# A change to a kernel

A Trainium2 kernel in Tile. Each change is traced through the code before it is run; then its result is given, and at the end why.

## The inputs

From the reference program:

~~~python
D_MODEL = 1024
BATCH = 1
SEQ = 512
DEPTH = 2
N_A_LAYERS = DEPTH // 2
N_B_LAYERS = DEPTH - N_A_LAYERS
D_FF = 2816
GMLP_EXPAND = 6
D_GMLP = GMLP_EXPAND * D_MODEL
D_GATE = D_GMLP // 2
SGU_GROUPS = 8
SGU_GROUP_DIM = D_GATE // SGU_GROUPS
CHUNK = 128
N_HEADS = 8
HEAD_DIM = D_MODEL // N_HEADS // 2
V_DIM = 2 * HEAD_DIM
Q_WIDTH = N_HEADS * 2 * HEAD_DIM
K_WIDTH = N_HEADS * 2 * HEAD_DIM
KV_WIDTH = K_WIDTH + N_HEADS * V_DIM
Q_BLOCK = 128
RMS_EPS = 1e-6
LN_EPS = 1e-5
kernel_name = "yoco_gmlp_diffattn_macaron_trunk"
_drawn_inputs = setup_inputs
def setup_inputs(seed: int = 0) -> dict:
    key = jax.random.key(seed)
    ks = jax.random.split(key, 20)
    f32 = jnp.float32
    def nrm(k, shape, scale):
        return jax.random.normal(k, shape, f32) * scale
    return {
        "x": nrm(ks[0], (BATCH, SEQ, D_MODEL), 1.0),
        "norm_g": 1.0 + nrm(ks[1], (DEPTH, 3, D_MODEL), 0.02),
        "ffn_w_gate_up": nrm(ks[2], (DEPTH, 2, D_MODEL, 2 * D_FF), D_MODEL ** -0.5),
        "ffn_w_down": nrm(ks[3], (DEPTH, 2, D_FF, D_MODEL), D_FF ** -0.5),
        "a_w_in": nrm(ks[4], (N_A_LAYERS, D_MODEL, D_GMLP), D_MODEL ** -0.5),
        "a_b_in": nrm(ks[5], (N_A_LAYERS, D_GMLP), 0.02),
        "a_ln_g": 1.0 + nrm(ks[6], (N_A_LAYERS, D_GATE), 0.02),
        "a_ln_b": nrm(ks[7], (N_A_LAYERS, D_GATE), 0.02),
        "a_w_s": nrm(ks[8], (N_A_LAYERS, SGU_GROUPS, CHUNK, CHUNK), CHUNK ** -0.5),
        "a_b_s": 1.0 + nrm(ks[9], (N_A_LAYERS, SGU_GROUPS, CHUNK), 0.02),
        "a_w_out": nrm(ks[10], (N_A_LAYERS, D_GATE, D_MODEL), D_GATE ** -0.5),
        "a_b_out": nrm(ks[11], (N_A_LAYERS, D_MODEL), 0.02),
        "kv_norm_g": 1.0 + nrm(ks[12], (D_MODEL,), 0.02),
        "w_kv": nrm(ks[13], (D_MODEL, KV_WIDTH), D_MODEL ** -0.5),
        "b_w_q": nrm(ks[14], (N_B_LAYERS, D_MODEL, Q_WIDTH), D_MODEL ** -0.5),
        "b_lambda": nrm(ks[15], (N_B_LAYERS, 4, HEAD_DIM), 0.1),
        "b_subln_g": 1.0 + nrm(ks[16], (N_B_LAYERS, V_DIM), 0.02),
        "b_w_o": nrm(ks[17], (N_B_LAYERS, N_HEADS * V_DIM, D_MODEL), (N_HEADS * V_DIM) ** -0.5),
        "final_norm_g": 1.0 + nrm(ks[18], (D_MODEL,), 0.02),
    }
def setup_inputs(seed=0):
    import zlib
    import numpy as np
    out = dict(_drawn_inputs(seed))
    spreads = {}
    factors = {'a_b_in': 2.778,
     'a_ln_g': 7.807,
     'a_ln_b': 7.704,
     'a_b_s': 5.455,
     'kv_norm_g': 5.776,
     'b_subln_g': 27.375,
     'final_norm_g': 8.304,
     'a_b_out': 7.156}
    for name, (base, spread) in spreads.items():
        noise = np.random.default_rng([zlib.crc32(name.encode()), seed]).standard_normal(out[name].shape)
        drawn = base * np.exp(spread * noise) if base else spread * noise
        out[name] = __import__('jax').numpy.asarray(drawn.astype(out[name].dtype))
    for name, factor in factors.items():
        out[name] = (out[name] * factor).astype(out[name].dtype)
    return out
~~~

## The kernel

This version passes the check below. Parts that the changes do not touch are left out, as marked.

~~~python
import math
from contextlib import ExitStack
import concourse.bass as bass
import concourse.tile as tile
from concourse import mybir
from concourse.masks import make_identity
from concourse._compat import with_exitstack
F32 = mybir.dt.float32
F32R = mybir.dt.float32r
BF16 = mybir.dt.bfloat16
I32 = mybir.dt.int32
AF = mybir.ActivationFunctionType
ALU = mybir.AluOpType
AX = mybir.AxisListType
P = 128
T = 512
D = 1024
KD = D // P
NCH = T // P
DFF = 2816
NF = DFF // P
DG = 3072
NG = DG // P
GROUPS = 8
HEADS = 8
HD = 64
RMS_EPS = 1e-6
LN_EPS = 1e-5
LAMBDA_INIT = 0.8 - 0.6 * math.exp(-0.3)
FFN_SPLIT = (8, 8, 6)
NQ = NF // 2
H = T // 2
REGIONS = {"k": 16, "r0": 7, "r1": 7, "r2": 7, "r3": 3, "r4": 4}
PAD, SHIFT = 64, 8
X2A, X2B, X1A, XT3, XT1, XT2, XT4 = range(7)
MIX_SPLIT = (8, 8, 8)
C_GAIN = 0
C_BU = C_GAIN + 8 * KD
C_LNG = C_BU + NG
C_LNB = C_LNG + NG
C_BOUT = C_LNB + NG
C_SUB = C_BOUT + KD
NCOL = C_SUB + 1
G_KV, G_FIN = 6, 7
LAGS = (2, 3, 5)
HALF = (slice(0, HD), slice(HD, P))
@with_exitstack
def trunk(ctx: ExitStack, tc: tile.TileContext, ins, out: bass.AP):
    nc = tc.nc
    cp = ctx.enter_context(tc.tile_pool(name="cp", bufs=1))
    qp = ctx.enter_context(tc.tile_pool(name="qp", bufs=2))
    kp = ctx.enter_context(tc.tile_pool(name="kp", bufs=1, side="right"))
    sp = ctx.enter_context(tc.tile_pool(name="sp", bufs=2, side="right"))
    gp = ctx.enter_context(tc.tile_pool(name="gp", bufs=4))
    wp = ctx.enter_context(tc.tile_pool(name="wp", bufs=3))
    ps = ctx.enter_context(tc.tile_pool(name="ps", bufs=8, space=bass.MemoryType.PSUM))
    def region(tag, dtype=F32):
        return cp.tile([P, REGIONS[tag] * T + (PAD if tag != "k" else 0)], dtype, tag=tag, name=tag)
    def units(t, n=1, at=0, stop=None):
        stop = t.shape[1] // T if stop is None else stop
        return [t[:, i * T : (i + n) * T] for i in range(at, stop - n + 1, n)]
    class Ring:
        def __init__(self, places):
            self.places, self.i = places, 0
        def __call__(self):
            self.i += 1
            return self.places[self.i % len(self.places)]
    def stream_room():
        return [u for t in ("r1", "r2", "r3") for u in units(region(t, F32R))]
    class Pairs:
        def __init__(self):
            self.free = []
        def pair(self):
            return tuple(gp.tile([P, 2, T], F32R, tag=t, name=t) for t in ("gh", "gl"))
        def __call__(self):
            if not self.free:
                hi, lo = self.pair()
                self.free = [(hi[:, i, :], lo[:, i, :]) for i in range(2)]
            return self.free.pop(0)
    def bank(name):
        return ps.tile([P, T], F32, tag="ps", name=name)
    def phase(name, bufs):
        return tc.tile_pool(name=name, bufs=bufs, reuse_waits="tile")
    hT = []
    for k in range(KD):
        hT.append(cp.tile([P, T], F32, tag=f"h{k}", name=f"h{k}"))
    col = kp.tile([P, NCOL], F32, tag="col", name="col")
    nc.scalar.dma_start(out=col, in_=ins["cols"])
    ident = kp.tile([P, P], F32, tag="ident", name="ident")
    make_identity(nc, ident)
    ones = kp.tile([P, 1], F32, tag="ones", name="ones")
    nc.vector.memset(ones, 1.0)
    def gain(w, k):
        return col[:, C_GAIN + w * KD + k : C_GAIN + w * KD + k + 1]
    class Tiles:
        def __init__(self, tag, dtype, n):
            self.tag, self.dtype, self.n, self.own, self.more, self.i = tag, dtype, n, None, 0, 0
        def extend(self, pool, more):
            self.own, self.more, self.i = pool, more, 0
        def __call__(self):
            mine = self.i < self.n
            self.i = (self.i + 1) % (self.n + self.more)
            return (wp if mine else self.own).tile(
                [P, 2 * T], self.dtype, tag=self.tag, name=self.tag, bufs=self.n if mine else self.more
            )
    source, high, low = Tiles("src", F32, 4), Tiles("whi", F32R, 3), Tiles("wlo", F32R, 3)
    def extend(pool, sources, operands):
        source.extend(pool, sources)
        high.extend(pool, operands)
        low.extend(pool, operands)
    def operand(t, n=2 * T, engine=nc.vector):
        return split(t[:, 0:n], (high()[:, 0:n], low()[:, 0:n]), engine)
    def weights(src, kt, cols=P, count=2, place=None, engine=nc.vector):
        n = kt * cols
        pieces = []
        for s in range(count):
            t = source()
            nc.sync.dma_start(out=t[:, 0:n], in_=src[:, s * n : (s + 1) * n])
            hi, lo = split(t[:, 0:n], place(s), engine) if place else operand(t, n, engine)
            pieces.append(tuple(y.rearrange("p (k c) -> p k c", k=kt) for y in (hi, lo)))
        return pieces
    def split(src, to, engine=nc.vector):
        hi, lo = to
        nc.scalar.copy(out=hi, in_=src)
        engine.tensor_tensor(out=lo, in0=src, in1=hi.bitcast(F32), op=ALU.subtract)
        return hi, lo
    def mm3(o, w, x, start, stop):
        nc.tensor.matmul(o, w[0], x[0], start=start, stop=False)
        nc.tensor.matmul(o, w[0], x[1], start=False, stop=False)
        nc.tensor.matmul(o, w[1], x[0], start=False, stop=stop)
    def rsqrt(x, n, name, keep="ry"):
        y = sp.tile([P, n], F32, tag="ry", name=name, bufs=4)
        i = sp.tile([P, n], I32, tag="ri", name=name + "i")
        nc.vector.tensor_scalar(
            out=i, in0=x.bitcast(I32), scalar1=1, scalar2=None, op0=ALU.logical_shift_right
        )
        nc.vector.tensor_scalar(
            out=y.bitcast(I32), in0=i, scalar1=-1.0, scalar2=float(0x5F3759DF), op0=ALU.mult, op1=ALU.add
        )
        for step in range(3):
            a = sp.tile([P, n], F32, tag="ra", name=name + "a")
            nc.vector.tensor_tensor(out=a, in0=y, in1=y, op=ALU.mult)
            b = sp.tile([P, n], F32, tag="rb", name=name + "b")
            nc.vector.scalar_tensor_tensor(
                out=b, in0=a, scalar=-0.5, in1=x, op0=ALU.mult, op1=ALU.mult
            )
            z = sp.tile([P, n], F32, tag=keep if step == 2 else "ry", name=name + "z", bufs=4)
            nc.vector.scalar_tensor_tensor(
                out=z, in0=b, scalar=1.5, in1=y, op0=ALU.add, op1=ALU.mult
            )
            y = z
        return y
    class Norm:
        def __init__(self, tokens=slice(0, T), engine=nc.gpsimd, acc=None):
            self.tokens, self.engine = tokens, engine
            self.n = (tokens.stop - tokens.start) // P
            self.acc, self.room = None, acc
            self.rb = None
        def tile(self, tag, **kw):
            return qp.tile([P, T], F32, tag=tag, name=tag, **kw)[:, 0 : self.n * P]
        def add(self, k, sq=None):
            sq = self.tile("sq") if sq is None else sq
            nc.scalar.activation(out=sq, in_=hT[k][:, self.tokens], func=AF.Square)
            if self.acc is None:
                self.acc = self.room if self.room is not None else self.tile("rb", bufs=1)
                self.engine.tensor_copy(out=self.acc, in_=sq)
            else:
                self.engine.tensor_tensor(out=self.acc, in0=self.acc, in1=sq, op=ALU.add)
        def sums(self):
            cps = bank("nps")
            for n in range(self.n):
                nc.tensor.matmul(
                    cps[:, n : n + 1], self.acc[:, n * P : (n + 1) * P], ones, start=True, stop=True
                )
            ms = sp.tile([P, self.n], F32, tag="ms", name="ms")
            nc.vector.tensor_scalar(
                out=ms, in0=cps[:, 0 : self.n], scalar1=1.0 / D, scalar2=RMS_EPS, op0=ALU.mult, op1=ALU.add
            )
            self.rcol = rsqrt(ms, self.n, "nr", keep="rcol")
        def spread(self):
            rps = bank("rps")
            for n in range(self.n):
                nc.tensor.matmul(
                    rps[:, n * P : (n + 1) * P],
                    self.rcol[:, n : n + 1].broadcast_to([P, P]),
                    ident,
                    start=True,
                    stop=True,
                )
            self.rb = self.tile("rb", bufs=1)
            nc.scalar.copy(out=self.rb, in_=rps[:, 0 : self.n * P])
    def scaled(w, k, to):
        hi, lo = to
        nc.scalar.activation(out=hi, in_=hT[k], func=AF.Copy, scale=gain(w, k))
        nc.vector.scalar_tensor_tensor(
            out=lo, in0=hT[k], scalar=gain(w, k), in1=hi.bitcast(F32), op0=ALU.mult, op1=ALU.subtract
        )
        return hi, lo
    def seven(w, i, rooms):
        raw, sums = (y.rearrange("p (s t) -> p s t", s=4) for y in rooms[i % 2])
        for at, k in ((2, 2 * i), (0, 2 * i + 1)):
            nc.scalar.activation(
                out=raw[:, at : at + 2, :], in_=hT[k].rearrange("p (s t) -> p s t", s=2),
                func=AF.Copy, scale=gain(w, k),
            )
        x = []
        for tag, n in ((f"r{i}", 7),) if i < 3 else (("r3", 3), ("r4", 4)):
            t = region(tag, F32R)[:, SHIFT : SHIFT + n * T].rearrange("p (l s t) -> p l s t", l=2, s=n)
            x += [(t[:, :, at : at + m, :], m) for at, m in (((0, 3), (3, 4)) if n == 7 else ((0, n),))]
        nc.vector.tensor_tensor(
            out=sums[:, 0:2, :], in0=raw[:, 1:3, :], in1=raw[:, 3:4, :].broadcast_to([P, 2, H]), op=ALU.subtract
# ... lines 212 to 214 left out
        )
        nc.vector.tensor_tensor(out=sums[:, 3, :], in0=raw[:, 0, :], in1=sums[:, 2, :], op=ALU.add)
        for (t, _), src in zip(x, (raw[:, 0:3, :], sums)):
            hi, lo = t[:, 0], t[:, 1]
# ... lines 219 to 221 left out
    def project(piece, x, name):
        o = bank(name)
        hi, lo = piece
        for k in range(KD):
            mm3(o, (hi[:, k, :], lo[:, k, :]), x[k], k == 0, k == KD - 1)
        return o
    def project2(pieces, x, norm):
        first = norm.rb is None
        a = project(pieces[0], x, "pa")
        if first:
            norm.sums()
        b = project(pieces[1], x, "pb")
        if first:
            norm.spread()
        return a, b
    def contract(pieces_of, g, update, last):
        nk = len(g)
        for dp in range(KD // 2):
            pieces = pieces_of(dp)
            banks = [bank("dps") for _ in pieces]
            def part(s, ks):
                hi, lo = pieces[s]
                for k in ks:
                    mm3(banks[s], (hi[:, k, :], lo[:, k, :]), g[k], k == 0, k == nk - 1)
            if dp == 0:
                part(0, range(nk - 2))
                part(1, range(nk - 2))
            for s, o in enumerate(banks):
                d = 2 * dp + s
                part(s, (nk - 2, nk - 1) if dp == 0 else range(nk))
                update(d, o)
                if last is not None:
                    last(d)
    class Next:
        def __init__(self, w, rooms=None, at=stream_room):
            self.w, self.at, self.rooms, self.x = w, at, rooms, []
            self.norm = Norm() if rooms is None else Norm(engine=nc.vector)
        def __call__(self, d):
            self.prepare(d)
            self.norm.add(d)
        def prepare(self, d):
            if self.rooms is None:
                if d == 0:
                    self.at = self.at()
                self.x.append(scaled(self.w, d, self.at[2 * d : 2 * d + 2]))
            else:
                if d == 0:
                    self.rooms = self.rooms()
                if d % 2:
                    self.x.append(seven(self.w, d // 2, self.rooms))
    def spare():
        return [
            tuple(gp.tile([P, 2 * T], F32, tag=t, name="spare") for t in ("gh", "gl")) for _ in range(2)
        ]
    def spare_k():
        u = units(region("k"), 2)
        return [u[0:2], u[2:4]]
    pairs = Pairs()
    def ffn(f, nxt, after, between=None):
        x, norm = nxt.x, nxt.norm
# ... lines 282 to 284 left out
        with phase("wf", 1) as wf:
            extend(wf, 3, 1)
            def load(b):
                t = source()
                nc.sync.dma_start(out=t, in_=ins["gu"][f, b[0], b[1]])
                return t
            def plus(out, a, b):
                nc.vector.tensor_tensor(out=out, in0=a, in1=b, op=ALU.add)
            def product(o, w, slot, first=False, kps=range(KD // 2)):
                hi, lo = (y.rearrange("p (a k c) -> p a k c", a=2, k=KD // 2) for y in w)
                for kp in kps:
                    xh, xl = x[kp][slot]
                    for a in range(2):
                        for n, (l, r) in enumerate(((hi, xh), (hi, xl), (lo, xh))):
                            nc.tensor.matmul(
                                o[:, a * H : (a + 1) * H], l[:, a, kp, :], r,
                                start=first and kp == 0 and a == 0 and n == 0, stop=False,
                                skip_group_check=True,
                            )
            def copied(o):
                t = ring_s()
                nc.scalar.copy(out=t, in_=o)
                return t
            def half(t, i):
                return t.rearrange("p (a h t) -> p a h t", a=2, h=2)[:, :, i, :]
            def by_tile(t):
                return t.rearrange("p (a t) -> p a t", a=2)
            class Quad:
                def __init__(self, q):
                    self.t, self.u = ring_t(), ring_u()
                    self.q = q
                def load(self, *names):
                    for n in names:
                        setattr(self, n, load((self.q, ("a11", "a12", "s1", "a22").index(n))))
                def sums(self):
                    self.s3 = source()
                    plus(self.s3, self.s1, self.a11)
                    plus(self.s1, self.s1, self.a22)
                def banks(self):
                    self.ra, self.rb, self.rc, self.rd = (bank("r" + n) for n in "abcd")
                def begin(self):
                    self.load("a11", "a12")
                    self.banks()
                    self.w11, self.w12 = operand(self.a11), operand(self.a12)
# ... lines 329 to 352 left out
                def m1(self, kps=range(KD // 2)):
                    product(self.ra, self.w11, X1A, True, kps)
                def m2(self, kps=range(KD // 2)):
                    product(self.rb, self.w12, X2A, True, kps)
                def c11(self):
                    self.r1 = copied(self.ra)
                    nc.vector.tensor_tensor(
                        out=half(self.t, 0), in0=by_tile(self.rb), in1=by_tile(self.r1), op=ALU.add
                    )
                def more(self):
                    plus(self.a11, self.a11, self.s1)
                def m6(self):
                    product(self.ra, operand(self.a11), XT2)
                    self.r2 = copied(self.ra)
                    plus(self.a12, self.a12, self.a11)
                def m5(self, kps=range(KD // 2)):
                    product(self.rc, self.ws1, XT1, True, kps)
                def m7(self):
                    product(self.ra, operand(self.s3), XT3)
                def m4(self, kps=range(KD // 2)):
                    product(self.rd, self.w22, XT4, True, kps)
                def c2(self):
                    r3 = copied(self.ra)
                    nc.vector.scalar_tensor_tensor(
                        out=half(self.u, 1), in0=by_tile(self.rc), scalar=-1.0, in1=by_tile(r3),
                        op0=ALU.mult, op1=ALU.subtract,
                    )
                    self.r3 = r3
                def c21(self):
                    nc.vector.tensor_tensor(
                        out=half(self.u, 0), in0=by_tile(self.rd), in1=by_tile(self.r3), op=ALU.subtract
                    )
                def m3(self):
                    product(self.rc, operand(self.a12), X2B)
                    nc.vector.tensor_tensor(
                        out=half(self.t, 1), in0=by_tile(self.rc), in1=by_tile(self.r2), op=ALU.add
                    )
                def gated(self):
                    t, u = by_tile(self.t), by_tile(self.u)
                    nc.vector.tensor_tensor(
                        out=t, in0=t, in1=norm.rb[:, None, :].broadcast_to([P, 2, T]), op=ALU.mult
                    )
                    nc.scalar.activation(out=self.t, in_=self.t, func=AF.Silu)
                    nc.vector.tensor_tensor(out=u, in0=t, in1=u, op=ALU.mult)
                    hi, lo = pairs.pair()
                    split(self.u, tuple(y.rearrange("p a t -> p (a t)") for y in (hi, lo)))
                    return [(hi[:, i, :], lo[:, i, :]) for i in range(2)]
            def settle():
                if norm.rb is None:
                    norm.spread()
                if norm.rbh is None:
                    norm.rbh = wf.tile([P, T], F32, tag="rbh", name="rbh", bufs=1)
                    nc.scalar.activation(out=norm.rbh, in_=norm.rb, func=AF.Copy, scale=0.5)
            norm.rbh = None
            q = 0
            for gi, size in enumerate(FFN_SPLIT):
# ... lines 409 to 461 left out
                def update(d, o, tokens=slice(0, T)):
                    h = hT[d][:, tokens]
                    nc.vector.tensor_tensor(out=o, in0=o, in1=norm.rbh[:, tokens], op=ALU.mult)
                    nc.vector.tensor_tensor(out=h, in0=o, in1=h, op=ALU.add)
                def pieces_of(dp):
                    to = (lambda s: place(2 * dp + s)) if place else None
                    return weights(ins[f"dn{gi}"][f, dp], size, place=to)
                last = gi == len(FFN_SPLIT) - 1
                place = None
                if last and after is None:
                    rest = [region(t, F32R) for t in ("r0", "r1", "r2", "r3", "r4")]
                    n = size * P
                    spots = [t[:, i : i + n] for t in rest for i in range(SHIFT, t.shape[1] - n + 1, n)]
                    def place(d):
                        return spots.pop(0), spots.pop(0)
                    finish(pieces_of, g, update)
                else:
                    contract(pieces_of, g, update, after if last else None)
            extend(None, 0, 0)
    def finish(pieces_of, g, update):
# ... lines 482 to 488 left out
        def scale_out(norm):
            for d in range(KD):
                h = hT[d][:, norm.tokens]
                o = ring_o()
                if d % 3 == 1:
                    nc.scalar.activation(out=h, in_=h, func=AF.Copy, scale=gain(G_FIN, d))
                    nc.gpsimd.tensor_tensor(out=o, in0=h, in1=norm.rb, op=ALU.mult)
                else:
                    nc.vector.scalar_tensor_tensor(
                        out=o, in0=h, scalar=gain(G_FIN, d), in1=norm.rb, op0=ALU.mult, op1=ALU.mult
                    )
                nc.sync.dma_start(out=out[d * P : (d + 1) * P, norm.tokens], in_=o)
        before = None
        for half in range(2):
            tokens = slice(half * H, (half + 1) * H)
            norm = Norm(tokens, nc.vector, acc[:, tokens])
            for d, (hi, lo) in enumerate(pieces):
# ... lines 506 to 511 left out
                if before is not None and d == 3:
                    before.spread()
                    scale_out(before)
                norm.add(d)
            before = norm
        norm.sums()
        norm.spread()
        scale_out(norm)
    def mixer(nxt, after):
        with phase("mx", 1) as mp:
            rest = units(region("r0")) + units(region("r4"))
            v = units(region("k")) + rest[0:8]
            ring_1, ring_2 = Ring(rest[8:10]), Ring([rest[10], mp.tile([P, T], F32, tag="t2", name="t2")])
            wsT = mp.tile([P, GROUPS, P], F32, tag="wsT", name="wsT")
# ... lines 526 to 530 left out
            bsb = mp.tile([P, GROUPS, P], F32, tag="bsb", name="bsb")
# ... lines 532 to 534 left out
            square = mp.tile([P, P], F32, tag="square", name="square")
            nc.gpsimd.memset(square, 1.0)
            rsb = mp.tile([P, GROUPS, P], F32, tag="rsb", name="rsb")
            x, norm = nxt.x, nxt.norm
            stats = [mp.tile([P, 6, 6], F32, tag=f"st{n}", name=f"st{n}") for n in range(NCH)]
            for c in range(6):
                bv = mp.tile([P, T], F32, tag="bv", name="bv", bufs=2)
                nc.gpsimd.dma_start(out=bv, in_=ins["bv"][:, c * T : (c + 1) * T].broadcast_to([P, T]))
                acc = [bank("vps") for _ in range(NCH)]
                for kh in range(2):
                    for s, (hi, lo) in enumerate(weights(ins["wv"][c, kh], 2, T)):
                        if c == 0 and kh == 1 and s == 1:
                            norm.sums()
                            for i in range(2):
                                gs = slice(4 * i, 4 * i + 4)
                                rp = bank("rsps")
                                nc.tensor.matmul(
                                    rp, square, wsT[:, gs, :].rearrange("p g t -> p (g t)"), start=True, stop=True
                                )
                                nc.scalar.copy(out=rsb[:, gs, :].rearrange("p g t -> p (g t)"), in_=rp)
# ... lines 555 to 565 left out
                for n in range(NCH):
                    t1 = ring_1()
                    nc.vector.scalar_tensor_tensor(
                        out=t1, in0=acc[n], scalar=rcol[:, n : n + 1], in1=bv, op0=ALU.mult, op1=ALU.add
                    )
                    vs = v[c * NCH + n]
                    nc.scalar.activation(out=vs, in_=t1, func=AF.Gelu)
                    nc.vector.bn_stats(out=stats[n][:, c, :], in_=vs)
            mv = mp.tile([P, NCH, 2], F32, tag="mv", name="mv")
            for n in range(NCH):
                nc.vector.bn_aggr(out=mv[:, n, :], in_=stats[n])
            ve = sp.tile([P, NCH], F32, tag="ve", name="ve")
            nc.vector.tensor_scalar(out=ve, in0=mv[:, :, 1], scalar1=LN_EPS, scalar2=None, op0=ALU.add)
            r = rsqrt(ve, NCH, "lr", keep="lr")
            for c in range(6):
                for n in range(NCH):
                    vs = v[c * NCH + n]
                    (nc.gpsimd if c % 2 else nc.vector).tensor_scalar(
                        out=vs, in0=vs, scalar1=mv[:, n, 0:1], scalar2=r[:, n : n + 1],
                        op0=ALU.subtract, op1=ALU.mult,
                    )
            def spatial(ct, ups):
                t1 = ring_1()
                nc.vector.tensor_tensor(out=t1, in0=ups, in1=norm.rb, op=ALU.mult)
                nc.scalar.activation(out=t1, in_=t1, func=AF.Gelu, bias=col[:, C_BU + ct : C_BU + ct + 1])
                gr = ct // (NG // GROUPS)
                sps = bank("sps")
                for n in range(NCH):
                    nc.tensor.matmul(
                        sps[:, n * P : (n + 1) * P], v[ct // NCH * NCH + n][:, ct % NCH * P : (ct % NCH + 1) * P], wsT[:, gr, :],
                        start=True, stop=True,
                    )
                rt = mp.tile([P, P], F32, tag="rt", name="rt", bufs=2)
                nc.vector.scalar_tensor_tensor(
                    out=rt, in0=rsb[:, gr, :], scalar=col[:, C_LNB + ct : C_LNB + ct + 1],
                    in1=bsb[:, gr, :], op0=ALU.mult, op1=ALU.add,
                )
                s = ring_2().rearrange("p (n t) -> p n t", n=NCH)
                nc.vector.scalar_tensor_tensor(
                    out=s, in0=sps.rearrange("p (n t) -> p n t", n=NCH),
                    scalar=col[:, C_LNG + ct : C_LNG + ct + 1],
                    in1=rt[:, None, :].broadcast_to([P, NCH, P]), op0=ALU.mult, op1=ALU.add,
                )
                nc.vector.tensor_tensor(
                    out=t1, in0=t1, in1=s.rearrange("p n t -> p (n t)"), op=ALU.mult
                )
                return split(t1, pairs())
            ct = 0
            for gi, size in enumerate(MIX_SPLIT):
# ... lines 615 to 625 left out
                def update(d, o, lastg=lastg):
                    if lastg:
                        nc.vector.scalar_tensor_tensor(
                            out=hT[d], in0=o, scalar=col[:, C_BOUT + d : C_BOUT + d + 1], in1=hT[d],
                            op0=ALU.add, op1=ALU.add,
                        )
                    else:
                        nc.vector.tensor_tensor(out=hT[d], in0=o, in1=hT[d], op=ALU.add)
                contract(
                    lambda dp: weights(ins["wo_a"][gi, dp], size), g, update, after if lastg else None
                )
    def kv_proj(nxt, keys, values, between):
        x, norm = nxt.x, nxt.norm
        with phase("ks", 2) as ap:
            h = 0
            for dp in range(HEADS // 2):
                for o in project2(weights(ins["wk"][dp], KD), x, norm):
                    t1 = ap.tile([P, T], F32, tag="t1", name="t1")
                    nc.vector.tensor_tensor(out=t1, in0=o, in1=norm.rb, op=ALU.mult)
                    kt = ap.tile([P, 2, T], F32R, tag="kt", name="kt")
                    for c in range(2):
                        hs, ls = HALF[c], HALF[1 - c]
                        nc.scalar.copy(out=kt[hs, c, :], in_=t1[hs, :])
                        nc.vector.tensor_tensor(
                            out=kt[ls, c, :], in0=t1[hs, :], in1=kt[hs, c, :].bitcast(F32), op=ALU.subtract
                        )
                    nc.gpsimd.dma_start(out=keys[h], in_=kt)
                    h += 1
                between(dp)
            for c in range(2):
# ... lines 656 to 666 left out
                for n in range(NCH):
                    vt = ap.tile([P, T], F32, tag="vt", name="vt")
# ... lines 669 to 672 left out
    def attention(nxt, kk, vv, rest, after):
        with phase("at", 2) as ap:
            ring_1, ring_2 = Ring(rest[0:1]), Ring(rest[1:3])
            identb = ap.tile([P, P], BF16, tag="identb", name="identb", bufs=1)
            nc.vector.tensor_copy(out=identb, in_=ident)
            neg = ap.tile([P, P], BF16, tag="neg", name="neg", bufs=1)
            nc.gpsimd.memset(neg, 0.0)
            nc.gpsimd.affine_select(
                out=neg, in_=neg, pattern=[[-1, P]], compare_op=ALU.is_ge, fill=-3.0e38,
                base=0, channel_multiplier=1,
            )
            lp = ring_1()[:, 0 : 4 * HD]
            nc.gpsimd.dma_start(out=lp, in_=ins["lam"].broadcast_to([P, 4 * HD]))
            lp = lp.rearrange("p (a b d) -> p a b d", a=2, b=2)
            lm = lp[:, :, 0, :]
            nc.vector.tensor_tensor(out=lm, in0=lp[:, :, 0, :], in1=lp[:, :, 1, :], op=ALU.mult)
            le = ap.tile([P, 2], F32, tag="le", name="le", bufs=1)
            nc.vector.tensor_reduce(out=le, in_=lm, axis=AX.X, op=ALU.add)
            lx = ap.tile([P, 2], F32, tag="lx", name="lx", bufs=1)
            nc.scalar.activation(out=lx, in_=le, func=AF.Exp)
            nl = ap.tile([P, 1], F32, tag="nl", name="nl", bufs=1)
            nc.vector.scalar_tensor_tensor(
                out=nl, in0=lx[:, 1:2], scalar=-LAMBDA_INIT, in1=lx[:, 0:1], op0=ALU.add, op1=ALU.subtract
            )
            sg = ap.tile([P, 1], F32, tag="sg", name="sg", bufs=1)
            nc.vector.tensor_scalar(
                out=sg, in0=col[:, C_SUB : C_SUB + 1], scalar1=1.0 - LAMBDA_INIT, scalar2=None, op0=ALU.mult
            )
            x, norm = nxt.x, nxt.norm
            def query(o):
                t1 = ring_1()
                nc.vector.tensor_tensor(out=t1, in0=o, in1=norm.rb, op=ALU.mult)
                ql = ap.tile([P, T], F32R, tag="ql", name="ql")
                qd = []
                for c in range(2):
                    qt = ap.tile([P, T], F32R, tag=f"q{c}", name=f"q{c}", bufs=2)
                    hs = HALF[c]
                    for to in (hs, HALF[1 - c]):
                        nc.scalar.copy(out=qt[to, :], in_=t1[hs, :])
                    nc.gpsimd.tensor_tensor(
                        out=ql[hs, :], in0=t1[hs, :], in1=qt[hs, :].bitcast(F32), op=ALU.subtract
                    )
                    qd.append(qt)
                return qd, ql
            def scores(h, qis, l0):
                (qd, ql), kt = q[h], kk[h]
                sc = [bank("sc"), bank("sc")]
                joined = []
                for slot, qi in enumerate(qis):
                    nk = (qi + 1) * P
                    nw = max(nk, 256)
                    qs = slice(qi * P, nk)
                    at = slot * 256
                    for c, s in enumerate(sc):
                        nc.tensor.matmul(
                            s[:, at : at + nw], qd[c][:, qs], kt[c][:, :nw], start=True, stop=False
                        )
                    for c, s in enumerate(sc):
                        hs = HALF[c]
                        nc.tensor.matmul(
                            s[:, at : at + nw], ql[hs, qs], kt[c][hs, :nw], start=False, stop=False
                        )
                    for s in sc:
                        nc.tensor.matmul(
                            s[:, at + qi * P : at + nk], identb, neg, start=False, stop=True
                        )
                for slot, qi in enumerate(qis):
                    nk = (qi + 1) * P
                    ks = slice(slot * 256, slot * 256 + nk)
                    mx = sp.tile([P, 2], F32, tag="mx", name="mx")
                    for c, s in enumerate(sc):
                        nc.vector.tensor_reduce(out=mx[:, c : c + 1], in_=s[:, ks], axis=AX.X, op=ALU.max)
                    nm = sp.tile([P, 2], F32, tag="nm", name="nm")
                    nc.vector.tensor_scalar(
                        out=nm, in0=mx, scalar1=-(HD ** -0.5), scalar2=None, op0=ALU.mult
                    )
                    pt = ap.tile([P, 2, nk], F32, tag=f"pt{qi}", name="pt", bufs=1)
                    l2 = sp.tile([P, 1], F32, tag="l2", name="l2")
                    for c, ls in ((1, l2), (0, l0[:, qi : qi + 1])):
                        nc.scalar.activation(
                            out=pt[:, c, :], in_=sc[c][:, ks], func=AF.Exp, bias=nm[:, c : c + 1],
                            scale=HD ** -0.5, accum_out=ls,
                        )
                    rl = sp.tile([P, 1], F32, tag="rl", name="rl")
                    nc.vector.reciprocal(out=rl, in_=l2)
                    r2 = sp.tile([P, 1], F32, tag="r2", name="r2")
                    nc.vector.scalar_tensor_tensor(
                        out=r2, in0=l0[:, qi : qi + 1], scalar=nl, in1=rl, op0=ALU.mult, op1=ALU.mult
                    )
                    a = pt[:, 0, :]
                    nc.vector.scalar_tensor_tensor(
                        out=a, in0=pt[:, 1, :], scalar=r2, in1=a, op0=ALU.mult, op1=ALU.add
                    )
                    joined.append(a)
                return joined
            def transposed(joined):
                aps = bank("aps")
                n = 0
                for a in joined:
                    for j in range(a.shape[1] // P):
                        nc.tensor.transpose(
                            out=aps[:, n : n + P], in_=a[:, j * P : (j + 1) * P], identity=ident
                        )
                        n += P
                aT = ring_2()
                nc.scalar.copy(out=aT[:, :n], in_=aps[:, :n])
                return aT
            def values(o, aT, h, qis):
                n = 0
                for qi in qis:
                    for j in range(qi + 1):
                        nc.tensor.matmul(
                            o[:, qi * P : (qi + 1) * P], aT[:, n : n + P],
                            vv[2 * j + h // 4][:, h % 4 * P : (h % 4 + 1) * P], start=j == 0, stop=j == qi,
                        )
                        n += P
            def subnorm(o, l0):
                rl = sp.tile([P, NCH], F32, tag="rl4", name="rl4")
                nc.vector.reciprocal(out=rl, in_=l0)
                sq = qp.tile([P, T], F32, tag="sq", name="osq").rearrange("p (n e) -> p n e", n=NCH)
                nc.scalar.activation(out=sq.rearrange("p n e -> p (n e)"), in_=o, func=AF.Square)
                ss = sp.tile([P, NCH], F32, tag="ss", name="ss")
                nc.vector.tensor_reduce(out=ss, in_=sq, axis=AX.X, op=ALU.add)
                for _ in range(2):
                    st = sp.tile([P, NCH], F32, tag="ss", name="ss")
                    nc.vector.tensor_tensor(out=st, in0=ss, in1=rl, op=ALU.mult)
                    ss = st
                ms = sp.tile([P, NCH], F32, tag="ms", name="oms")
                nc.vector.tensor_scalar(
                    out=ms, in0=ss, scalar1=1.0 / P, scalar2=RMS_EPS, op0=ALU.mult, op1=ALU.add
                )
                r = rsqrt(ms, NCH, "or")
                rr = sp.tile([P, NCH], F32, tag="rr", name="rr")
                nc.vector.tensor_tensor(out=rr, in0=r, in1=rl, op=ALU.mult)
                on = qp.tile([P, T], F32, tag="sq", name="on").rearrange("p (n e) -> p n e", n=NCH)
                nc.vector.tensor_tensor(
                    out=on, in0=o.rearrange("p (n e) -> p n e", n=NCH),
                    in1=rr[:, :, None].broadcast_to([P, NCH, P]), op=ALU.mult,
                )
                return on
            def headed(on):
                otp = bank("otp")
                for n in range(NCH):
                    nc.tensor.transpose(out=otp[:, n * P : (n + 1) * P], in_=on[:, n, :], identity=ident)
                oh, ol = pairs()
                nc.scalar.activation(out=oh, in_=otp, func=AF.Copy, scale=sg)
                nc.vector.scalar_tensor_tensor(
                    out=ol, in0=otp, scalar=sg, in1=oh.bitcast(F32), op0=ALU.mult, op1=ALU.subtract
                )
                return oh, ol
            g, q, a, aT, o, l0, on, held = [], [], {}, {}, {}, {}, {}, {}
            half, wo = KD // 2, []
            def queries():
                for h in range(2, HEADS):
                    if h % 2 == 0:
                        pieces = weights(ins["wq"][h // 2], KD, engine=nc.gpsimd)
                    hi, lo = pieces[h % 2]
                    qps = bank("qps")
                    for k in range(KD):
                        mm3(qps, (hi[:, k, :], lo[:, k, :]), x[k], k == 0, k == KD - 1)
                        if k == KD - 1:
                            q.append(query(qps))
                        yield
            def early():
                for dp in range(half):
                    for s, (hi, lo) in enumerate(weights(ins["wo_b"][0, dp], half, engine=nc.gpsimd)):
                        d, ds = 2 * dp + s, bank("dps")
                        for k in range(half):
                            mm3(ds, (hi[:, k, :], lo[:, k, :]), g[k], k == 0, k == half - 1)
                            if k == half - 1:
                                nc.vector.tensor_tensor(out=hT[d], in0=ds, in1=hT[d], op=ALU.add)
                            yield
            def late(d):
                ds = bank("dps")
                hi, lo = wo[d]
                for k in range(half - 1):
                    mm3(ds, (hi[:, k, :], lo[:, k, :]), g[half + k], k == 0, False)
                held[d] = ds
# ... lines 851 to 858 left out
            for i in range(nu + LAGS[2] + 1):
# ... lines 860 to 863 left out
                if i < nu:
                    h, qis = units[i]
                    if qis[0] == 0:
                        l0[h] = sp.tile([P, NCH], F32, tag="l0", name="l0", bufs=3)
                    a[i] = scores(h, qis, l0[h])
                want = min(no, max(0, 4 * (i - (nu - 2 * nb + 1))))
                while done_o < want:
                    next(fill_o)
# ... lines 872 to 876 left out
                if 0 <= j < nu:
# ... lines 878 to 881 left out
                    if qis[0] == NCH - 1:
                        on[h] = subnorm(o.pop(h), l0.pop(h))
                j = i - LAGS[2]
                if 0 <= j < nu and units[j][1][0] == NCH - 1:
                    g.append(headed(on.pop(units[j][0])))
                if nu - 1 <= i < nu - 1 + half:
                    dp = i - nu + 1
                    wo += weights(
                        ins["wo_b"][1, dp], half, engine=nc.gpsimd,
                        place=lambda s: kk[2 * dp + s],
                    )
                if LAGS[2] - nb <= i - nu < LAGS[2] - nb + 2:
                    late(len(held))
                    late(len(held))
            for d in range(KD):
                if len(held) < KD:
                    late(len(held))
                hi, lo = wo[d]
                mm3(held[d], (hi[:, half - 1, :], lo[:, half - 1, :]), g[-1], False, True)
                nc.vector.tensor_tensor(out=hT[d], in0=held[d], in1=hT[d], op=ALU.add)
                after(d)
    keys = nc.dram_tensor("keys", (HEADS, P, 2, T), F32R, kind="Internal").ap()
    values = nc.dram_tensor("values", (P, NCH, D), F32, kind="Internal").ap()
    nxt = Next(0, spare)
    class Feed:
        def load(self, i):
            for k in (2 * i, 2 * i + 1):
                nc.sync.dma_start(out=hT[k], in_=ins["x"][:, k, :])
        def prepare(self, i):
            for k in (2 * i, 2 * i + 1):
                nxt.prepare(k)
        def sums(self):
            place = [u for y in [gp.tile([P, 2 * T], F32, tag=t, name="sq") for t in ("gh", "gl") * 2] for u in units(y)]
            for k in range(KD):
                nxt.norm.add(k, place[k])
    n2 = Next(1)
    ffn(0, nxt, n2, Feed())
    n3 = Next(2, spare_k)
    mixer(n2, n3)
    n4 = Next(G_KV, at=lambda: units(region("k", F32R)))
    ffn(1, n3, n4)
    n5 = Next(3, spare)
    n5.norm = n4.norm
    def while_keys(dp):
        for d in (2 * dp, 2 * dp + 1):
            n5.prepare(d)
# ... lines 928 to 942 left out
def _pairs(w, kt):
    k, n = w.shape
    assert k == kt * P
    w = w.reshape(kt, P, n // (2 * P), 2, P)
    return w.transpose(2, 1, 3, 0, 4).reshape(n // (2 * P), P, 2 * kt * P)
def _rows(w):
    k, n = w.shape
    w = w.reshape(2, 4, P, n // T, T)
    return w.transpose(3, 0, 2, 1, 4).reshape(n // T, 2, P, 4 * T)
def _cols(v):
    return v.reshape(-1, P).T
def _layout(i):
# ... lines 955 to 977 left out
    o["bv"] = a["a_b_in"][0, DG:].reshape(1, DG)
    o["lam"] = a["b_lambda"][0].reshape(1, 4 * HD)
    o["cols"] = np.concatenate(
        [
# ... lines 982 to 989 left out
        ],
        axis=1,
    )
    return {k: np.ascontiguousarray(v) for k, v in o.items()}
def kernel(**inputs):
# ... lines 995 to 999 left out
    for name, a in _layout(inputs).items():
        arrays[f"in_{name}"] = a
        ins[name] = nc.dram_tensor(f"in_{name}", a.shape, mybir.dt.from_np(a.dtype), kind="ExternalInput").ap()
    out = nc.dram_tensor("out", (D, T), F32, kind="ExternalOutput").ap()
# ... lines 1004 to 1008 left out
~~~

## The check

Each version is built for the chip and then run in the instruction-level simulator with its race detector on. The run must end, and the outputs must be finite and agree with the reference within bounds. A version can fail by a data race, a semaphore race, a deadlock, NaN or inf, wrong values, a read of memory that it has not written, or a refusal by the build. The simulator fills memory that was never written with NaN and refuses most reads of bytes that still belong to an earlier tile. Tile gives a tile its slot at its first write; tiles of one tag take their slots in the order in which the code first writes them, while other ready work may be reordered; a deadlock over slots is found when the kernel is built. The race detector takes semaphore waits and drains, with what follows from them, as order. Queue order serves between TensorE's matmuls and transposes, except in the row-tile case below; on another engine it does not order a compute instruction's write after an earlier compute instruction's read, whatever the distance. It also counts as data races, when nothing orders them, two engines on one PSUM bank and 32-partition quadrant, reads included; two matmuls from different row tiles of one tiling mode into one bank and quadrant; and two Pool instructions in which different Q7 cores both read or both write the same 16 partitions, the cores being counted from each operand's start partition. A wait on an engine's compute instruction covers its earlier compute instructions. Most reads of SBUF or PSUM bytes last written under another tensor's name are refused, padding included.

## Change 1, to the kernel above

~~~diff
--- before.py
+++ after.py
@@ -128,28 +128,31 @@
         nc.tensor.matmul(o, w[0], x[0], start=start, stop=False)
         nc.tensor.matmul(o, w[0], x[1], start=False, stop=False)
         nc.tensor.matmul(o, w[1], x[0], start=False, stop=stop)
-    def rsqrt(x, n, name, keep="ry"):
-        y = sp.tile([P, n], F32, tag="ry", name=name, bufs=4)
-        i = sp.tile([P, n], I32, tag="ri", name=name + "i")
-        nc.vector.tensor_scalar(
-            out=i, in0=x.bitcast(I32), scalar1=1, scalar2=None, op0=ALU.logical_shift_right
+    C2, C1, C0 = 0.39755464, -1.29562372, 1.89804978
+    def rsqrt(x, n, name, keep="rr"):
+        def step(tag, f, **kw):
+            t = sp.tile([P, n], F32, tag=tag, name=name + tag, **kw)
+            f(out=t)
+            return t
+        def times(u, v, tag):
+            return step(tag, lambda out: nc.vector.tensor_tensor(out=out, in0=u, in1=v, op=ALU.mult))
+        def stt(u, c, v, op0, tag, **kw):
+            return step(
+                tag,
+                lambda out: nc.vector.scalar_tensor_tensor(out=out, in0=u, scalar=c, in1=v, op0=op0, op1=ALU.mult),
+                **kw,
+            )
+        y = step(
+            "ry",
+            lambda out: nc.vector.tensor_scalar(
+                out=out.bitcast(I32), in0=x.bitcast(I32), scalar1=-0.5, scalar2=float(0x5F350000),
+                op0=ALU.mult, op1=ALU.add,
+            ),
         )
-        nc.vector.tensor_scalar(
-            out=y.bitcast(I32), in0=i, scalar1=-1.0, scalar2=float(0x5F3759DF), op0=ALU.mult, op1=ALU.add
-        )
-        for step in range(3):
-            a = sp.tile([P, n], F32, tag="ra", name=name + "a")
-            nc.vector.tensor_tensor(out=a, in0=y, in1=y, op=ALU.mult)
-            b = sp.tile([P, n], F32, tag="rb", name=name + "b")
-            nc.vector.scalar_tensor_tensor(
-                out=b, in0=a, scalar=-0.5, in1=x, op0=ALU.mult, op1=ALU.mult
-            )
-            z = sp.tile([P, n], F32, tag=keep if step == 2 else "ry", name=name + "z", bufs=4)
-            nc.vector.scalar_tensor_tensor(
-                out=z, in0=b, scalar=1.5, in1=y, op0=ALU.add, op1=ALU.mult
-            )
-            y = z
-        return y
+        h = times(times(y, y, "ra"), x, "ra")
+        z = stt(stt(h, C1 / C2, h, ALU.add, "rb"), C0 / C2, y, ALU.add, "ry")
+        b = stt(times(z, z, "ra"), -0.5 * C2**3, x, ALU.mult, "rb")
+        return stt(b, 1.5 * C2, z, ALU.add, keep, bufs=4)
     class Norm:
         def __init__(self, tokens=slice(0, T), engine=nc.gpsimd, acc=None):
             self.tokens, self.engine = tokens, engine
@@ -701,7 +704,9 @@
             x, norm = nxt.x, nxt.norm
             def query(o):
                 t1 = ring_1()
-                nc.vector.tensor_tensor(out=t1, in0=o, in1=norm.rb, op=ALU.mult)
+                nc.vector.scalar_tensor_tensor(
+                    out=t1, in0=o, scalar=HD ** -0.5, in1=norm.rb, op0=ALU.mult, op1=ALU.mult
+                )
                 ql = ap.tile([P, T], F32R, tag="ql", name="ql")
                 qd = []
                 for c in range(2):
@@ -739,19 +744,16 @@
                 for slot, qi in enumerate(qis):
                     nk = (qi + 1) * P
                     ks = slice(slot * 256, slot * 256 + nk)
-                    mx = sp.tile([P, 2], F32, tag="mx", name="mx")
+                    nm = sp.tile([P, 2], F32, tag="nm", name="nm")
                     for c, s in enumerate(sc):
-                        nc.vector.tensor_reduce(out=mx[:, c : c + 1], in_=s[:, ks], axis=AX.X, op=ALU.max)
-                    nm = sp.tile([P, 2], F32, tag="nm", name="nm")
-                    nc.vector.tensor_scalar(
-                        out=nm, in0=mx, scalar1=-(HD ** -0.5), scalar2=None, op0=ALU.mult
-                    )
+                        nc.vector.tensor_reduce(
+                            out=nm[:, c : c + 1], in_=s[:, ks], axis=AX.X, op=ALU.max, negate=True
+                        )
                     pt = ap.tile([P, 2, nk], F32, tag=f"pt{qi}", name="pt", bufs=1)
                     l2 = sp.tile([P, 1], F32, tag="l2", name="l2")
                     for c, ls in ((1, l2), (0, l0[:, qi : qi + 1])):
                         nc.scalar.activation(
-                            out=pt[:, c, :], in_=sc[c][:, ks], func=AF.Exp, bias=nm[:, c : c + 1],
-                            scale=HD ** -0.5, accum_out=ls,
+                            out=pt[:, c, :], in_=sc[c][:, ks], func=AF.Exp, bias=nm[:, c : c + 1], accum_out=ls
                         )
                     rl = sp.tile([P, 1], F32, tag="rl", name="rl")
                     nc.vector.reciprocal(out=rl, in_=l2)
@@ -787,23 +789,21 @@
                         )
                         n += P
             def subnorm(o, l0):
-                rl = sp.tile([P, NCH], F32, tag="rl4", name="rl4")
-                nc.vector.reciprocal(out=rl, in_=l0)
                 sq = qp.tile([P, T], F32, tag="sq", name="osq").rearrange("p (n e) -> p n e", n=NCH)
-                nc.scalar.activation(out=sq.rearrange("p n e -> p (n e)"), in_=o, func=AF.Square)
                 ss = sp.tile([P, NCH], F32, tag="ss", name="ss")
-                nc.vector.tensor_reduce(out=ss, in_=sq, axis=AX.X, op=ALU.add)
-                for _ in range(2):
-                    st = sp.tile([P, NCH], F32, tag="ss", name="ss")
-                    nc.vector.tensor_tensor(out=st, in0=ss, in1=rl, op=ALU.mult)
-                    ss = st
+                for n in range(NCH):
+                    nc.scalar.activation(
+                        out=sq[:, n, :], in_=o[:, n * P : (n + 1) * P], func=AF.Square, accum_out=ss[:, n : n + 1]
+                    )
+                el = sp.tile([P, NCH], F32, tag="el", name="el")
+                nc.vector.scalar_tensor_tensor(
+                    out=el, in0=l0, scalar=RMS_EPS, in1=l0, op0=ALU.mult, op1=ALU.mult
+                )
                 ms = sp.tile([P, NCH], F32, tag="ms", name="oms")
-                nc.vector.tensor_scalar(
-                    out=ms, in0=ss, scalar1=1.0 / P, scalar2=RMS_EPS, op0=ALU.mult, op1=ALU.add
+                nc.vector.scalar_tensor_tensor(
+                    out=ms, in0=ss, scalar=1.0 / P, in1=el, op0=ALU.mult, op1=ALU.add
                 )
-                r = rsqrt(ms, NCH, "or")
-                rr = sp.tile([P, NCH], F32, tag="rr", name="rr")
-                nc.vector.tensor_tensor(out=rr, in0=r, in1=rl, op=ALU.mult)
+                rr = rsqrt(ms, NCH, "or")
                 on = qp.tile([P, T], F32, tag="sq", name="on").rearrange("p (n e) -> p n e", n=NCH)
                 nc.vector.tensor_tensor(
                     out=on, in0=o.rearrange("p (n e) -> p n e", n=NCH),
~~~

### Trace

1. The diff, hunk by hunk.
   - `rsqrt` becomes one multiply-add seed, one quadratic step and one Newton step. Pool `sp`: tag `ri` goes, `ry` falls from `bufs=4` to the default 2, `ra` and `rb` stay, and the result goes in tag `keep` (default now `rr`) with `bufs=4`.
   - `query` multiplies by `HD ** -0.5` while evacuating the PSUM bank.
   - `scores` drops tag `mx`, writes `nm` by `tensor_reduce(..., negate=True)`, and drops `scale` from the Exp.
   - `subnorm` drops `rl4` and the `ss` chain. It takes four Square activations with `accum_out`, adds tag `el`, and calls `rsqrt` directly for `rr`.

2. Seed. `scalar1=-0.5, scalar2=float(0x5F350000)` acts on `x.bitcast(I32)`, with int32 output.
   - The Trainium skill states that VectorE computes in FP32 and converts integers, exact only below 2^24. Bits near 1.07e9 are therefore rounded by at most 64, about 2^-17 of a binade, which is harmless for a seed.
   - 0x5F350000 has 15 significant bits above 16 zeros, so the immediate is exact.
   - For x=1: 0x3F800000/2 = 0x1FC00000, and the seed is 0x3F750000 = 0.957. For x=4 it is 0x3EF50000 = 0.4785. The sign and size are right. The old shift is simply replaced by the half.

3. Is the algebra right when z carries a factor 1/C2?
   - `h` = x·y². The inner `stt` gives (h + C1/C2)·h, and the outer gives (that + C0/C2)·y. So z = y·p(h)/C2 with p = C2h²+C1h+C0.
   - Newton on Z = C2·z gives z·(1.5·C2 − 0.5·C2³·x·z²). The code forms b = z²·(−0.5·C2³)·x, then (b + 1.5·C2)·z. These are identical.

4. Is one quadratic and one Newton step accurate enough? p(h)·sqrt(h), worked by hand:
   - h=0.90: 0.32202−1.16606+1.89805 = 1.05401, times 0.94868 = 0.99992.
   - h=0.95: 1.02600·0.97468 = 1.00002.
   - h=1.00: 0.99998.
   - h=1.05: 0.97595·1.02470 = 1.00005.
   
   Seed range: the old constant is good to about 3.4%, and the new one is lower by 154079/2^23 = 0.018 of a unit, which lowers y by 0.9 to 1.8%. So h runs over about 0.90 to 1.05. The seed at x=1 gives h=0.916, inside that range. An error of 1e-4 becomes 1.5·1e-8 after Newton, which is below fp32 rounding.

5. Slots in `rsqrt`. Can the two-slot tags deadlock?
   - `ra`: y² in slot 0; h in slot 1, reading slot 0; z² needs slot 0, whose last reader was h. It is free.
   - `rb`: the polynomial in slot 0 and b in slot 1. In the next call slot 0 was last read by z.
   - `ry`: y in slot 0, last read when z is written; z in slot 1, last read by the result. The next call's y waits for the earlier z's writer, which does not depend on it.
   - No returned tile lies in `ry` any more, so no long-lived holder blocks the smaller tag. `rcol` and `lr` keep four slots as before.
   - Every tag is requested with one bufs value: `ry`, `ra`, `rb` default; `rr` only from here, since `subnorm`'s own `rr` allocation is deleted. The `rb` of `Norm` is in pool `qp`, a different pool.

6. Names and closures. `step` calls `f(out=t)`, and each lambda's parameter is `out`, so the outer DRAM `out` is only shadowed. `bufs=4` travels through `**kw` to `sp.tile`. For `bufs`, `stt` does not pass it to the instruction. `times(times(y, y, "ra"), x, "ra")` evaluates the inner tile first, so first writes follow code order.

7. `query`. Operands: `o` in PSUM, `norm.rb` in SBUF, `t1` in SBUF. That is one PSUM input, which the Trainium skill's limit for VectorE allows. 1/8 is a power of two, so `qt` and `ql` are exact eighths of the old ones and the split loses nothing. Does any query bypass the function? The printed loop covers heads 2 to 7 through `query(qps)`. The first two heads start in omitted lines, but `query` is the only printed producer of the `(qd, ql)` pair that `scores` unpacks.

8. Masking with unscaled Exp. Masked cells get −3.0e38 plus a small score, then plus `nm`. Magnitude stays under 3.4e38, so it is finite, and the table's saturation gives 0. With scores already scaled, exp(s − max) matches the old exp(s/8 − max/8).

9. Does `negate=True` give −max? For c=0,1 it writes `nm[:, 0:1]` and `nm[:, 1:2]`, both columns before the two Exp reads. Negating inputs instead would yield −min, which would break on the mask. The Trainium skill does not say; negating the reduction result is the ordinary sense of the flag beside `op=ALU.max`, and nothing printed contradicts it. This remains the one residual uncertainty. The removed multiply carried a same-engine wait on `mx`; the ScalarE wait now attaches to the reduces through the `nm` tile.

10. `subnorm` algebra. Old: rl·rsqrt(ss·rl²/P + eps). New: rsqrt(ss/P + eps·l0²), the same after pulling out 1/l0. `el` = (l0·eps)·l0, and `ms` = ss·(1/P)+el. `l0` has its four columns written by Exp accumulators for qi 0 to 3 before the last unit's `subnorm`, as `l0.pop(h)` after qi = NCH−1 shows. Sums lie between 1 and a few hundred, so neither overflow nor a zero radicand arises.

11. `accum_out` into `ss[:, n:n+1]`, n=0..3, from `o[:, n*P:(n+1)*P]`. Does it add to unwritten memory? The Exp form writes fresh `l2` tiles the same way; rotating slots would accumulate stale sums otherwise, and the skill describes the accumulator as summed in the engine. All four columns are written before `ms` reads `ss`. ScalarE reads of `o` and the later VectorE `on` share a bank across engines; Tile serialises that pair.

12. The `osq` tile is now only written. Its slot in `qp` tag `sq` is reused after the activations, a tracked write-after-write. Two tiles per call alternate as before: `on` is made at lag 3 and read at lag 5, ahead of the next head's `subnorm`.

13. Space: removed `ri`, `mx`, `rl4` and two `ry` slots; added `el` and two more `rr` slots. All are at most 16 bytes of payload, so use shrinks.

14. Weighing. No ordering, slot or value fault was found. The riskiest new access is the negated reduce feeding the Exp bias, closed by `out=nm[:, c : c + 1]` for both c and by the normal meaning of the flag. The forecast is that the version passes.

Verdict before the run: it passes the check (chance of passing: 89 in 100).

### Result

The version passed the check. It also gave the right result on a Trainium2 chip.

## Why change 1 passed

A near version was refused by the build:

~~~text
AssertionError: In a pool, same tags must have the same bufs, align_bytes and offset, but bufs 4 != 2 or align_bytes 32 != 32 or offset None != None for ry
  line 804, in subnorm: rr = rsqrt(ms, NCH, "or")
  line 155, in rsqrt: return stt(b, 1.5 * C2, z, ALU.add, keep, bufs=4)
  line 140, in stt: return step(
  line 134, in step: t = sp.tile([P, n], F32, tag=tag, name=name + tag, **kw)
~~~

From that version to this one:

~~~diff
--- before.py
+++ after.py
@@ -130,5 +130,5 @@
         nc.tensor.matmul(o, w[1], x[0], start=False, stop=stop)
     C2, C1, C0 = 0.39755464, -1.29562372, 1.89804978
-    def rsqrt(x, n, name, keep="ry"):
+    def rsqrt(x, n, name, keep="rr"):
         def step(tag, f, **kw):
             t = sp.tile([P, n], F32, tag=tag, name=name + tag, **kw)
@@ -756,7 +756,9 @@
                             out=pt[:, c, :], in_=sc[c][:, ks], func=AF.Exp, bias=nm[:, c : c + 1], accum_out=ls
                         )
+                    rl = sp.tile([P, 1], F32, tag="rl", name="rl")
+                    nc.vector.reciprocal(out=rl, in_=l2)
                     r2 = sp.tile([P, 1], F32, tag="r2", name="r2")
                     nc.vector.scalar_tensor_tensor(
-                        out=r2, in0=l0[:, qi : qi + 1], scalar=nl, in1=l2, op0=ALU.mult, op1=ALU.divide
+                        out=r2, in0=l0[:, qi : qi + 1], scalar=nl, in1=rl, op0=ALU.mult, op1=ALU.mult
                     )
                     a = pt[:, 0, :]
~~~

The riskiest line is `return stt(b, 1.5 * C2, z, ALU.add, keep, bufs=4)`. It asks for four slots under whatever tag `keep` names, while the seed and the intermediate `z` now take tag `ry` with no `bufs`, which means the `sp` pool's default of 2.

`def rsqrt(x, n, name, keep="rr"):` keeps the two requests apart. The printed calls that name a tag use `rcol` and `lr`; `rsqrt(ms, NCH, "or")` in `subnorm` takes the default.

The near version had `keep="ry"`. Its message, "bufs 4 != 2 ... for ry", runs through that `subnorm` call to the `bufs=4` line, so the build refused one tag requested with two slot counts. That rule comes from the message.

The passing kernel before the change also defaulted to `ry`, but every `ry` tile there, the final one included, carried `bufs=4`. The new name is safe in turn because `subnorm` no longer allocates its own `rr` at the default 2 slots.

The values hold too: z carries 1/C2, and the factors `-0.5 * C2**3` and `1.5 * C2` cancel it exactly. By hand, the quadratic is within 1e-4 for h from 0.90 to 1.05, and the seed gives h of about 0.914 to 1.042.

The trace in hindsight. The forecast was right. Step 5 decided it: "Every tag is requested with one bufs value", with `rr` free because "`subnorm`'s own `rr` allocation is deleted". That is the rule in the near version's message.

Step 12 placed `on` at lag 3 and ahead of the next head's `subnorm` on lines that are left out. Step 7 likewise did not see the first two heads' queries.

Step 9 left open whether `negate=True` gives minus the maximum; the simulator pass supports that reading, and the right result on the chip supports it there. Step 11's doubt about `accum_out` adding to unwritten bytes is settled the same way.

To carry over. When a helper's tiles change their `bufs` under a tag, list every request for that tag in the pool, including those reached through a default argument such as `keep`, and check that all ask for the same `bufs`.
